# A change to a kernel

A Trainium2 kernel in Tile. Each change is traced through the code before it is run; then its result is given, and at the end why.

## The inputs

From the reference program:

~~~python
D_MODEL = 1024
BATCH = 1
SEQ = 1024
DEPTH = 1
DEC_BATCH = 8
DEC_SEQ = 8
PAST_LEN = 8192
PAGE_SIZE = 128
EPS = 1e-6
POOL_WINDOWS = (2, 4, 8, 16)
N_POOL_GROUPS = len(POOL_WINDOWS)
D_POOL = D_MODEL // 2
POOL_GROUP = D_POOL // N_POOL_GROUPS
POOL_BUF = max(POOL_WINDOWS) - 1
SSM_EXPAND = 2
D_INNER = SSM_EXPAND * D_MODEL
HEAD_DIM = 64
N_HEADS = D_INNER // HEAD_DIM
N_BC_GROUPS = 4
HEADS_PER_GROUP = N_HEADS // N_BC_GROUPS
D_STATE = 128
CONV_W = 4
D_XBC = D_INNER + 2 * N_BC_GROUPS * D_STATE
CHUNK = 128
N_BRANCH = 2
SPLITS = (D_POOL, 2 * D_POOL, 2 * D_POOL + D_INNER, 2 * D_POOL + D_INNER + D_XBC,
          2 * D_POOL + D_INNER + D_XBC + N_HEADS)
IN_COLS = 2 * D_POOL + D_INNER + D_XBC + N_HEADS + N_BRANCH * D_MODEL
kernel_name = "pool_ssd_gated_hybrid_step"
_drawn_inputs = setup_inputs
def setup_inputs(seed: int = 0) -> dict:
    key = jax.random.key(seed)
    ks = jax.random.split(key, 24)
    nrm = lambda k, shape, s: jax.random.normal(k, shape, jnp.float32) * s
    dt0 = jnp.exp(jax.random.uniform(ks[13], (DEPTH, N_HEADS), jnp.float32, np.log(1e-3), np.log(1e-1)))
    return {
        "x_prompt": nrm(ks[0], (BATCH, SEQ, D_MODEL), 1.0),
        "x_sample": nrm(ks[1], (DEC_BATCH, DEC_SEQ, D_MODEL), 1.0),
        "state_pool": nrm(ks[2], (DEPTH, DEC_BATCH, POOL_BUF, D_POOL), 1.0),
        "state_conv": nrm(ks[3], (DEPTH, DEC_BATCH, CONV_W - 1, D_XBC), 1.0),
        "state_ssm": nrm(ks[4], (DEPTH, DEC_BATCH, N_HEADS, HEAD_DIM, D_STATE), 0.5),
        "c_prompt": nrm(ks[5], (BATCH, D_MODEL), 1.0),
        "c_sample": nrm(ks[6], (DEC_BATCH, D_MODEL), 1.0),
        "w_ada": nrm(ks[7], (DEPTH, D_MODEL, 3 * D_MODEL), 0.5 * D_MODEL ** -0.5),
        "b_ada": nrm(ks[8], (DEPTH, 3 * D_MODEL), 0.02),
        "norm_g": 1.0 + nrm(ks[9], (DEPTH, D_MODEL), 0.05),
        "w_in": nrm(ks[10], (DEPTH, D_MODEL, IN_COLS), D_MODEL ** -0.5),
        "conv_w": nrm(ks[11], (DEPTH, CONV_W, D_XBC), CONV_W ** -0.5),
        "conv_b": nrm(ks[12], (DEPTH, D_XBC), 0.02),
        "dt_bias": dt0 + jnp.log(-jnp.expm1(-dt0)),
        "a_log": jnp.log(jax.random.uniform(ks[14], (DEPTH, N_HEADS), jnp.float32, 1.0, 16.0)),
        "d_skip": 1.0 + nrm(ks[15], (DEPTH, N_HEADS), 0.1),
        "ssm_norm_g": 1.0 + nrm(ks[16], (DEPTH, D_INNER), 0.05),
        "pool_w": nrm(ks[17], (DEPTH, N_POOL_GROUPS, POOL_GROUP, POOL_GROUP), POOL_GROUP ** -0.5),
        "pool_scale": 1.0 + nrm(ks[18], (DEPTH, D_POOL), 0.1),
        "w_pool_out": nrm(ks[19], (DEPTH, D_POOL, D_MODEL), D_POOL ** -0.5),
        "w_ssm_out": nrm(ks[20], (DEPTH, D_INNER, D_MODEL), D_INNER ** -0.5),
        "w_o": nrm(ks[21], (DEPTH, D_MODEL, D_MODEL), D_MODEL ** -0.5),
        "final_g": 1.0 + nrm(ks[22], (D_MODEL,), 0.05),
    }
def setup_inputs(seed=0):
    import zlib
    import numpy as np
    out = dict(_drawn_inputs(seed))
    spreads = {}
    factors = {'d_skip': 8.0, 'ssm_norm_g': 7.011, 'pool_scale': 5.987}
    for name, (base, spread) in spreads.items():
        noise = np.random.default_rng([zlib.crc32(name.encode()), seed]).standard_normal(out[name].shape)
        drawn = base * np.exp(spread * noise) if base else spread * noise
        out[name] = __import__('jax').numpy.asarray(drawn.astype(out[name].dtype))
    for name, factor in factors.items():
        out[name] = (out[name] * factor).astype(out[name].dtype)
    return out
~~~

## The kernel

This version passes the check below. Parts that the changes do not touch are left out, as marked.

~~~python
from contextlib import ExitStack
import concourse.bass as bass
import concourse.tile as tile
from concourse import mybir
from concourse.masks import make_identity
from concourse._compat import with_exitstack
F32 = mybir.dt.float32
F32R = mybir.dt.float32r
AF = mybir.ActivationFunctionType
ALU = mybir.AluOpType
PSUM = bass.MemoryType.PSUM
DRAM = bass.MemoryType.DRAM
# ... lines 13 to 17 left out
P = 128
D = 1024
KT = D // P
SEQ = 1024
NB = 8
NS = 64
T = SEQ + NS
DI = 2048
NH = 32
# ... lines 27 to 33 left out
XG = (2, 5, 9)
BLK = tuple((a * 128, min(b * 128, 1088) - a * 128) for a, b in zip((0,) + XG, XG))
GB = ((0, 384), (384, 352), (736, 352))
WINS = (2, 4, 8, 16)
HF, SB = T // 2, T // 4
FAR = 1e30
@with_exitstack
def tile_pool_ssd_step(
    ctx: ExitStack, tc: tile.TileContext,
    x_prompt, x_sample, state_pool, state_conv, state_ssm, c_prompt, c_sample,
    w_ada, b_ada, norm_g, w_in, conv_w, conv_b, dt_bias, a_log, d_skip, ssm_norm_g,
    pool_w, pool_scale, w_pool_out, w_ssm_out, w_o, final_g,
    y_prompt, y_sample, new_pool_p, new_conv_p, new_ssm_p, new_pool_s, new_conv_s, new_ssm_s,
):
    nc = tc.nc
    uid = [0]
    def nm(s):
        uid[0] += 1
        return f"{s}_{uid[0]}"
    cp = ctx.enter_context(tc.tile_pool(name="cp", bufs=1))
    wp = ctx.enter_context(tc.tile_pool(name="wp", bufs=3))
    sm = ctx.enter_context(tc.tile_pool(name="sm", bufs=2))
# ... lines 56 to 58 left out
    kept = []
    def open_(name, bufs, side="left"):
        cm = tc.tile_pool(name=name, bufs=bufs, side=side, reuse_waits="tile")
        kept.append(cm)
        return cm.__enter__()
    def close(n=1):
        for _ in range(n):
            kept.pop().__exit__(None, None, None)
    hp = open_("hp", 8)
    hs = open_("hs", 3)
    pa = open_("pa", 1)
    right = tc.tile_pool(name="tf", bufs=1, side="right", reuse_waits="tile")
# ... lines 71 to 77 left out
    def PB():
        return psB.tile([P, 512], F32, tag="ps", name=nm("ps"))
    def PA():
        return psA.tile([P, 512], F32, tag="mm", name=nm("mm"))
    def const(shape, name, dt=F32):
        return cp.tile(shape, dt, tag=name, name=name)
    load = nc.sync.dma_start
    store_ = nc.scalar.dma_start
    mm = nc.tensor.matmul
    act = nc.scalar.activation
    V = nc.vector
    ident = const([P, P], "ident")
    make_identity(nc, ident)
    blk = const([NS, NB], "blk")
    nc.gpsimd.memset(blk, 1.0)
    nc.gpsimd.affine_select(blk, blk, [[-8, NB]], ALU.is_ge, 0.0, base=0, channel_multiplier=1)
    nc.gpsimd.affine_select(blk, blk, [[8, NB]], ALU.is_ge, 0.0, base=7, channel_multiplier=-1)
    ones = const([P, P], "ones")
    nc.gpsimd.memset(ones, 1.0)
    eps = const([P, 1], "eps")
    nc.gpsimd.memset(eps, EPS)
# ... lines 99 to 104 stand in the diff
    vb = sm.tile([44, P], F32, tag="stc", name="vb", bufs=4)
    store_(vb[0:16, :], b_ada[0, 0:2048].rearrange("(m p) -> m p", p=P))
    store_(vb[16:24, :], norm_g[0].rearrange("(m p) -> m p", p=P))
    store_(vb[24:40, :], ssm_norm_g[0].rearrange("(m p) -> m p", p=P))
    store_(vb[40:44, :], pool_scale[0].rearrange("(m p) -> m p", p=P))
    act(c9, c9, AF.Silu)
    scT = const([P, KT, 32], "scT")
    nc.gpsimd.memset(scT, 0.0)
    ps = PB()
    for k in range(KT):
        nc.tensor.transpose(ps[:, k * 9:k * 9 + 9], c9[:, k * P:(k + 1) * P], ident[:9, :9])
    V.tensor_copy(scT[:, :, 0:9], ps[:, :72].rearrange("p (k b) -> p k b", b=9))
    vT = const([P, 44], "vT")
    ps = PB()
    nc.tensor.transpose(ps[:, :44], vb, ident[:44, :44])
# ... lines 120 to 132 stand in the diff
    def prep(src, nk):
        out = []
        with tc.high_priority(PRI):
            for k0 in range(0, nk, 4):
                raw = raw_()
                load(raw, src[k0 * P:(k0 + 4) * P, :].rearrange("(k p) c -> p k c", p=P))
                out.append(split(raw))
        return out
    def wcols(c0):
        return lambda: prep(w_in[0, :, c0:c0 + P], KT)
    xr = []
    xbig = [Y4(hs, F32), Y4(hs, F32)]
    ss = const([P, 9], "ss")
    rs = const([P, 9], "rs")
    hh_ = [None] * KT
    hl_ = [None] * KT
    def x_load(i):
        n = P if i < 8 else NS
# ... lines 151 to 165 stand in the diff
        c = 0
        for i in range((0, *XG)[g3], XG[g3]):
# ... lines 168 to 177 stand in the diff
    pm, wraw = [None] * 2, {}
    wbig = [Y4(hp, F32), Y4(hp, F32)]
    md = const([P, 16, 9], "md")
    def ada_load(part, k):
        w = wbig[k // 4][:, k % 4, :D] if part == 0 else G((P, D))
        wraw[part, k] = w.rearrange("p (s c) -> p s c", s=2)
        load(wraw[part, k], w_ada[0, k * P:(k + 1) * P, 0:2 * D].rearrange("p (s h c) -> p s h c", s=2, h=2)[:, :, part])
    def ada_mm(part, k):
        if k == 0:
            pm[part] = PB()
        for j in range(4):
            mm(pm[part][32 * j:32 * j + 32, :256], scT[:, k, :], wraw[part, k][:, j // 2, j % 2 * 256:j % 2 * 256 + 256],
               start=(k == 0), stop=(k == KT - 1))
    def ada_end(part):
        mr = pa.tile([P, 256], F32, tag="rawA", name=nm("mr"), bufs=3)
        act(mr, pm[part][:, :256], AF.Copy)
        ps = PB()
# ... lines 195 to 197 left out
        for s in (1, 0):
            m4 = slice(8 * s + 4 * part, 8 * s + 4 * part + 4)
            V.tensor_tensor(md[:, m4].rearrange("p (j i) b -> p j i b", i=2), pv[:, 2 * s:2 * s + 2, :, 0:9],
                            vT[:, m4].rearrange("p (j i) -> p j i", i=2).unsqueeze(3).to_broadcast([P, 2, 2, 9]), ALU.add)
            if s:
                V.tensor_tensor(md[:, m4], md[:, m4],
                                vT[:, 16 + 4 * part:20 + 4 * part].unsqueeze(2).to_broadcast([P, 4, 9]), ALU.mult)
    hb = []
    def h_tile(k, j):
# ... lines 207 to 213 stand in the diff
            hh_[k], hl_[k] = h_tile(k, 0), h_tile(k, 1)
# ... lines 215 to 233 stand in the diff
        for i in traced[len(traced) if begin else line[0]:]:
            if i.engine in engines:
                if i.engine in line[1]:
                    tc.add_manual_dep(i, line[1][i.engine], mybir.DependencyInfo(
                        mybir.DependencyClass.NoSync, mybir.DependencyReason.DATA), reason="in_line")
                line[1][i.engine] = i.name
        line[0] = len(traced)
    def gemm(w, rh, rl, nk, done, blocks=GB):
        for _ in gemm_(w, rh, rl, nk, done, blocks):
            pass
    def gemm_(w, rh, rl, nk, done, blocks=GB):
        for o, n in blocks:
            ps = PA()
            for k in range(nk):
                hi, lo = w[k // 4]
                a, b = hi[:, k % 4, :], lo[:, k % 4, :]
                mm(ps[:, :n], a, rh[k][:, o:o + n], start=(k == 0), stop=False)
                mm(ps[:, :n], a, rl[k][:, o:o + n], start=False, stop=False)
                mm(ps[:, :n], b, rh[k][:, o:o + n], start=False, stop=(k == nk - 1))
# ... lines 253 to 255 left out
    dtb = const([P, 2], "dtb")
    Dv = const([P, 16], "Dv")
    cvT = pa.tile([P, 120], F32, tag="cvT", name="cvT")
    def late_loads():
        va = sm.tile([120, P], F32, tag="stc", name="va", bufs=4)
        load(va[0:96, :], conv_w[0].rearrange("k (m p) -> (k m) p", p=P))
        load(va[96:120, :], conv_b[0].rearrange("(m p) -> m p", p=P))
        V.memset(dtb, 0.0)
        load(dtb[0:NH, 0:1], dt_bias[0].rearrange("(h o) -> h o", o=1))
        dk = sm.tile([16, 2], F32, tag="rsm", name="dk")
        load(dk, d_skip[0].rearrange("(m h) -> m h", h=2))
        yield
        dx = sm.tile([16, 2, 64], F32, tag="stc", name="dx", bufs=4)
        V.tensor_copy(dx, dk.unsqueeze(2).to_broadcast([16, 2, 64]))
        ps = PB()
        nc.tensor.transpose(ps[:, :120], va, ident[:120, :120])
        nc.tensor.transpose(ps[:, 120:136], dx.rearrange("m h r -> m (h r)"), ident[:16, :16])
        V.tensor_copy(cvT, ps[:, :120])
        V.tensor_copy(Dv, ps[:, 120:136])
    def dram(name, shape, dt=F32):
        return dr.tile(list(shape), dt, tag=name, name=name)
    acs_d, E_d, dts_d = dram("acs_d", [9, NH, P]), dram("E_d", [NH, NS]), dram("dts_d", [P, T])
# ... lines 278 to 286 left out
    def behind(engine, n=0):
        of = (i for i in reversed(nc.cur_bb.bb.instructions) if i.engine == engine)
        for _ in range(n):
            next(of)
        return tc.issue_after(next(of))
    def splits():
# ... lines 293 to 296 left out
        def paced():
            return highs[min(made[0] + 3, len(highs) - 1)]
        def begin(n):
            raws[n] = gas[0].tile([P, 4, P], F32, tag="pw", name=nm("pw"), bufs=2)
            with tc.issue_after(paced()):
                store_(raws[n], jobs[n][0].rearrange("(k p) c -> p k c", p=P))
        def halve(n):
            raw, gain = raws[n], jobs[n][1]
            hi = gas[0].tile([P, 4, P], F32R, tag="ph", name=nm("ph"), bufs=1)
            with tc.issue_after(paced()):
                if gain is not None:
                    for k in range(4):
                        act(raw[:, k], raw[:, k], AF.Copy, scale=vT[:, gain + k:gain + k + 1])
                act(hi, raw, AF.Copy)
                store_(jobs[n][2][:, 0], hi.bitcast(F32))
            nc.gpsimd.tensor_tensor(raw.bitcast(F32R), raw, hi.bitcast(F32), ALU.subtract)
        def end(n):
            with behind(mybir.EngineType.SP):
                load(jobs[n][2][:, 1], raws.pop(n))
        at = {}
        for n in range(len(jobs)):
            for f, step in ((end, 5), (begin, 0), (halve, 3)):
                at.setdefault(n * 17 // 5 + step, []).append((f, n))
# ... lines 320 to 326 left out
    def ready(d):
        def ws():
            with tc.high_priority(PRI):
                hi, lo = wtiles()
                load(hi.bitcast(F32), d[:, 0])
                load(lo.bitcast(F32), d[:, 1])
            return [(hi, lo)]
        return ws
    S2, S1, S3 = [None] * 4, [None] * 4, [None] * 4
    def a_part(i, j):
        sl = lambda s: slice(HF * i + SB * s, HF * i + SB * s + SB)
        return lambda k, s: (hh_[4 * j + k][:, sl(s)], hl_[4 * j + k][:, sl(s)])
    def s_part(lst):
        return lambda k, s: (lst[k][:, 0, SB * s:SB * s + SB], lst[k][:, 1, SB * s:SB * s + SB])
    def s4_part(k, s):
        sl = slice(HF + SB * s, HF + SB * s + SB)
        return hh_[k][:, sl], hl_[k][:, sl]
    def combine():
        L_, R_ = slice(0, HF), slice(HF, T)
        big = []
        def parts(src, hi, lo, gps):
            act(hi, src, AF.Copy)
            (nc.gpsimd if gps else V).tensor_tensor(lo, src, hi.bitcast(F32), ALU.subtract)
        def part(lst, k, src, gps=False):
            if lst is S1:
                lst[k] = (hs.tile([P, 2, HF], F32R, tag="sq", name="S1", bufs=1) if k == 3 else R((P, 2, HF), F32R))
            else:
                if k == 0:
                    big.append(Y4(hs).rearrange("p k (j n) -> p k j n", j=2))
                lst[k] = big[-1][:, k]
            parts(src, lst[k][:, 0], lst[k][:, 1], gps)
        for k in range(4):
            a, b = tf[k], tf[k + 4]
            V.tensor_tensor(b[:, R_], a[:, R_], b[:, R_], ALU.add)
            V.tensor_tensor(a[:, R_], a[:, L_], a[:, R_], ALU.subtract)
            V.tensor_tensor(a[:, L_], b[:, R_], a[:, L_], ALU.subtract)
            part(S2, k, a[:, L_])
        for k in range(4):
            part(S3, k, tf[k][:, R_])
        for k in range(4):
            a, b = tf[k], tf[k + 4]
# ... lines 368 to 374 stand in the diff
            with tc.high_priority(pri):
                raws = []
                for j in range(2):
                    r = pa.tile([P, 4, 2, P], F32, tag="rawA", name=nm("rawA"), bufs=3)
                    rows_ = w_in[0, j * 512:(j + 1) * 512]
                    if c1 == c0 + P:
                        load(r, rows_[:, c0:c0 + 2 * P].rearrange("(k p) (t c) -> p k t c", p=P, c=P))
                    else:
                        for t, c in enumerate((c0, c1)):
                            load(r[:, :, t], rows_[:, c:c + P].rearrange("(k p) c -> p k c", p=P))
                    raws.append(r)
            b11, b12, b21, b22 = raws[0][:, :, 0], raws[0][:, :, 1], raws[1][:, :, 0], raws[1][:, :, 1]
# ... lines 387 to 393 stand in the diff
            def steps():
                t3, t2 = raw_(), raw_()
                diff(t3, b22, b12)
                yield
# ... lines 398 to 404 stand in the diff
                yield
                diff(b12, b12, b11)
                add(b12)
                if not early:
                    add(b21)
                    diff(t2, t2, b21, eng=nc.gpsimd)
# ... lines 411 to 419 stand in the diff
    def product(w, A, use):
        for s in range(2):
            turn[0] ^= 1
            p = (PA if turn[0] else PB)()[:, :SB]
            for k in range(4):
                hi, lo = w[0][:, k], w[1][:, k]
                ah, al = A(k, s)
                mm(p, hi, ah, start=(k == 0), stop=False)
                mm(p, hi, al, start=False, stop=False)
                mm(p, lo, ah, start=False, stop=(k == 3))
            with tc.high_priority(PRI):
                use(s, p)
    def strassen(w, d0, d1, early=False):
        def tmp(tag):
            return pa.tile([P, 2, SB], F32, tag=tag, name=nm(tag))
        def add(x, y):
            return lambda s, p: V.tensor_tensor(y[:, s], x[:, s], p, ALU.add)
# ... lines 437 to 442 left out
        def fourth(s, p):
            out(d1, HF, u3, c2)(s, p)
            add(u2, u2)(s, p)
        s1, u2, u3, c2 = tmp("s1"), tmp("u2"), tmp("u3"), tmp("c2")
        if early:
            def fifth(s, p):
                out(d0, HF, s1, u3, ALU.subtract)(s, u3[:, s])
                out(d1, HF, s1, c2)(s, p)
                add(u2, u2)(s, p)
            product(w[0], a_part(0, 0), lambda s, p: act(s1[:, s], p, AF.Copy))
            yield
            product(w[1], a_part(0, 1), out(d0, 0, s1, c2))
            yield
            product(w[2], a_part(1, 1), lambda s, p: act(u3[:, s], p, AF.Copy))
            yield
            product(w[3], s_part(S2), add(s1, u2))
            yield
            product(w[4], s_part(S3), add(u2, s1))
# ... lines 461 to 463 left out
            product(w[6], s4_part, out(d1, 0, u2, u2))
            return
        product(w[0], a_part(0, 0), lambda s, p: act(s1[:, s], p, AF.Copy))
        yield
        product(w[1], s_part(S2), add(s1, u2))
        yield
        product(w[2], s_part(S3), add(u2, u3))
# ... lines 471 to 473 left out
        product(w[4], a_part(0, 1), out(d0, 0, s1, s1))
        yield
        product(w[5], a_part(1, 1), out(d0, HF, u3, u3, ALU.subtract))
        yield
        product(w[6], s4_part, out(d1, 0, u2, u2))
    def pair(c0, c1, f0, f1, pri=PRI, early=False):
        def run(w):
            w, prep = w
            prep_q.remove(prep)
            for _ in prep:
                pass
            its = [f0, f1]
            for n, _ in enumerate(strassen(w, *[next(it) for it in its], early)):
# ... lines 487 to 490 left out
            for it in its:
                next(it, None)
            later.extend(its)
        get_w = pair_w(c0, c1, pri, early)
        def ws():
            w = get_w()
            for it in (f0, f1):
                next(it)
# ... lines 499 to 501 left out
    def step():
        while later:
            if next(later[0], later) is not later:
                return
            later.pop(0)
    def between(n):
        with behind(mybir.EngineType.DVE):
            if n != 3:
                step()
            if n in (3, 4, 5) and prep_q:
                next(prep_q[0], None)
            while n == 6 and later:
                step()
    def to_dram(func, dst):
        yield
        def done(o, n, comb, buf):
            s = (o % HF) // SB
            comb(buf[:, s])
            act(buf[:, s], buf[:, s], func)
            if s:
                store_(dst[:, o + n - HF:o + n], buf.rearrange("p s n -> p (s n)"))
        yield done
    def dt_w():
# ... lines 525 to 542 stand in the diff
        return gas[0].tile(list(shape), F32, tag="GA", name=nm("GA"), bufs=7)
    def small(shape, tag, bufs):
        return gas[0].tile(list(shape), F32, tag=tag, name=nm(tag), bufs=bufs)
    yp_ = [None] * 4
    def u_unit(gi):
        L = gi + 1
        stp = sm.tile([120, P], F32, tag="stc", name=nm("stp"), bufs=4)
        load(stp, state_pool[0, :, :, gi * P:(gi + 1) * P].rearrange("b t c -> (b t) c"))
# ... lines 551 to 554 left out
        us = small([P, NB, 23], "us", 1)
# ... lines 556 to 562 left out
        ps = PB()
        nc.tensor.transpose(ps[:, :120], stp, ident[:120, :120])
        V.tensor_copy(us[:, :, 0:15], ps[:, :120].rearrange("p (b t) -> p b t", t=15))
        u64 = sm.tile([P, NB, 8], F32, tag="rsm", name=nm("u64"))
# ... lines 567 to 571 left out
        ab = [GA([P, T]) for _ in range(2)]
        for l in range(L):
            st = 1 << l
            o0 = 2 * st - 1
            b = ab[l % 2]
            bv = small([P, NB, 23], "bv", 2)
            V.tensor_tensor(b[:, o0:15 + SEQ], a[:, o0:15 + SEQ], a[:, o0 - st:15 + SEQ - st], ALU.add)
            V.tensor_tensor(bv[:, :, o0:], av[:, :, o0:], av[:, :, o0 - st:23 - st], ALU.add)
# ... lines 580 to 584 left out
        V.scalar_tensor_tensor(d[:, :SEQ], a[:, 15:15 + SEQ], 1.0 / wn, up[:, 15:15 + SEQ], ALU.mult, ALU.subtract)
        e = sm.tile([P, 15], F32, tag="edge", name=nm("edge"), bufs=1)
        V.tensor_tensor(e[:, :wn - 1], a[:, 15:15 + wn - 1], rc[:, :wn - 1], ALU.mult)
        V.tensor_tensor(d[:, :wn - 1], e[:, :wn - 1], up[:, 15:15 + wn - 1], ALU.subtract)
        V.scalar_tensor_tensor(d[:, SEQ:].rearrange("p (b t) -> p b t", t=8), av[:, :, 15:], 1.0 / wn,
                               us[:, :, 15:], ALU.mult, ALU.subtract)
        yield 1
        yield 1
        ps = PB()
# ... lines 594 to 598 left out
        store_(new_pool_p[0, 0, :, gi * P:(gi + 1) * P], o15)
        store_(new_pool_s[0, :, 7:15, gi * P:(gi + 1) * P], o64)
        y = up[:, :T]
        for o, n in BLK:
            ps = PB()
            mm(ps[:, :n], pwt, d[:, o:o + n], start=True, stop=True)
            act(y[:, o:o + n], ps[:, :n], AF.Copy, scale=pscl[:, gi:gi + 1])
        yp_[gi] = y
        yield 1
    def zp_unit(gi):
        yield
        sz = GA([P, T])
        def done(o, n, comb, buf):
            comb(sz[:, o:o + n])
            act(sz[:, o:o + n], sz[:, o:o + n], AF.Silu)
        yield done
        yield
        V.tensor_tensor(sz, yp_[gi], sz, ALU.mult)
        store_(yp_d[:, gi], sz)
        yield 1
    def first():
        ET = mybir.EngineType
        every = (ET.PE, ET.Activation, ET.DVE, ET.Pool, ET.SP)
        in_line(every, True)
        raws = {}
        def w_load(t, j):
            raws[t, j] = raw_()
            c = C_G + D + t * P
            load(raws[t, j], w_in[0, j * 512:(j + 1) * 512, c:c + P].rearrange("(k p) c -> p k c", p=P))
        w = {}
# ... lines 629 to 724 stand in the diff
        load(stc, state_conv[0, :, :, mc * P:(mc + 1) * P].rearrange("b t c -> (b t) c"))
        yield
        rp = GA([P, CW_])
        seg = rp[:, SEQ + 3:CW_].rearrange("p (b t) -> p b t", t=11)
        V.memset(rp[:, 0:3], 0.0)
        ps = PB()
# ... lines 731 to 744 left out
        act(d[:, :n], rp[:, 0:n], AF.Identity, scale=cvT[:, mc:mc + 1], bias=cvT[:, 96 + mc:97 + mc])
        yield
        for k in range(1, 4):
            V.scalar_tensor_tensor(d[:, :n], rp[:, k:k + n], cvT[:, 24 * k + mc:24 * k + mc + 1], d[:, :n],
                                   ALU.mult, ALU.add)
            if k < 3:
                yield 1
        s64 = sm.tile([P, NB, 8], F32, tag="rsm", name=nm("s64"))
        act(d[:, :SEQ], d[:, :SEQ], AF.Silu)
        act(s64, d[:, SEQ + 3:CW_].rearrange("p (b t) -> p b t", t=11)[:, :, 0:8], AF.Silu)
        store_(dst[:, :SEQ], d[:, :SEQ])
        store_(dst[:, SEQ:], s64.rearrange("p b t -> p (b t)"))
        ps = PB()
# ... lines 758 to 760 left out
        store_(new_conv_p[0, 0, :, mc * P:(mc + 1) * P], o27[0:3])
        store_(new_conv_s[0, :, :, mc * P:(mc + 1) * P], o27[3:27])
        yield 1
    gate_d = dram("gate_d", [NB + 1, D])
    sel9 = const([P, NB + 1], "sel9")
# ... lines 766 to 768 left out
    def gate_unit(half):
        c = slice(2 * D + half * 512, 2 * D + half * 512 + 512)
        def ws():
            out = []
            for j in range(4):
                w = GA([P, 2, 512])
                load(w, w_ada[0, 2 * j * P:(2 * j + 2) * P, c].rearrange("(k p) c -> p k c", p=P))
                out.append(w)
            return out
        def run(w):
            bg = GA([P, 512])[:NB + 1]
            load(bg, b_ada[0, c].partition_broadcast(NB + 1))
            pg = PB()
            for kk in range(2):
                for r in range(4):
                    k = 4 * kk + r
                    mm(pg[32 * r:32 * r + 32, :], scT[:, k, :], w[k // 2][:, k % 2], start=(kk == 0), stop=(kk == 1))
            gs = pa.tile([P, 512], F32, tag="c2", name=nm("gs"))
            act(gs, pg, AF.Copy)
            yield
            ps = PB()
            mm(ps[:NB + 1, :], sel9, gs, start=True, stop=True)
            V.tensor_tensor(bg, ps[:NB + 1, :], bg, ALU.add)
            store_(gate_d[:, half * 512:half * 512 + 512], bg)
        return (ws, run)
    H0B = 4
    def dt_end():
# ... lines 796 to 798 left out
        nc.gpsimd.affine_select(maskS, maskS, [[8, NB], [1, 8]], ALU.is_ge, 0.0, base=0, channel_multiplier=-1)
        nc.gpsimd.affine_select(maskS, maskS, [[-8, NB], [0, 8]], ALU.is_ge, 0.0, base=0, channel_multiplier=1)
        nc.gpsimd.tensor_copy(blkS.rearrange("p (b i) -> p b i", i=8), blk.unsqueeze(2).to_broadcast([NS, NB, 8]))
# ... lines 802 to 805 left out
        s1 = sp.tile([P, NS], F32, tag="bt", name="s1", bufs=2)
        load(s0, dts_d[:, :SEQ])
        load(s1, dts_d[:, SEQ:])
# ... lines 809 to 816 left out
        for c0 in (0, 4, 8):
            ps = PB()
# ... lines 819 to 821 left out
            for c in cs:
                n = P if c < 8 else NS
                nc.tensor.transpose(ps[:n, (c - c0) * P:(c - c0 + 1) * P], s0[:, c * P:c * P + n] if c < 8 else s1, ident)
# ... lines 825 to 831 left out
        act(e, e, AF.Exp, scale=-1.0)
# ... lines 833 to 835 left out
        V.reciprocal(q, q)
        V.tensor_tensor(e, e, q, ALU.mult)
        V.tensor_tensor(s2, e, e, ALU.mult)
        V.tensor_scalar(p, s2, 1.0 / 17, None, ALU.mult)
        yield
        for kk in (15, 13, 11, 9, 7, 5, 3):
            V.scalar_tensor_tensor(p, p, 1.0 / kk, s2, ALU.add, ALU.mult)
            if kk in (11, 5):
                yield
        V.scalar_tensor_tensor(p, p, 1.0, e, ALU.add, ALU.mult)
        dt = dtT.rearrange("p c h -> p (c h)")
        V.scalar_tensor_tensor(dt, p, 2.0, r, ALU.mult, ALU.add)
# ... lines 848 to 874 left out
        ps = PB()
# ... lines 876 to 923 left out
    def spt(shape, tag, bufs, dt=F32):
        return sp.tile(list(shape), dt, tag=tag, name=nm(tag), bufs=bufs)
    def ssd_samples(g):
# ... lines 927 to 944 left out
        px = PB()
# ... lines 946 to 961 left out
        for hf in range(2):
# ... lines 963 to 965 left out
            px = PB()
# ... lines 967 to 1045 left out
    light = zpairs + gpairs
# ... lines 1047 to 1054 left out
    def ckt(shape, tag, bufs=2):
# ... lines 1056 to 1075 left out
    def chunk(g, c):
# ... lines 1077 to 1083 left out
        if c > 0:
            cE = ckt([P, 8, P], "cE")
            act(cE, dec, AF.Exp, scale=-1.0)
# ... lines 1087 to 1091 left out
        px = PB()
        for q in range(4):
            nc.tensor.transpose(px[:, q * P:(q + 1) * P], xb[:, q], ident)
        pbc = PB()
        nc.tensor.transpose(pbc[:, :P], Bf, ident)
        mm(pbc[:, P:2 * P], Bf, Cf, start=True, stop=True)
# ... lines 1098 to 1101 left out
        pxv = px.rearrange("p (h d) -> p h d", d=64)
        heads = slice(8 * g, 8 * g + 8)
        xd = ckt([P, 8, 64], "xd", 2)
        V.tensor_tensor(xd, pxv, dtT[:, c, heads].unsqueeze(2).to_broadcast([P, 8, 64]), ALU.mult)
        xw = ckt([P, 8, 64], "xw", 1)
        V.tensor_tensor(xw, pxv, wdT[:, c, heads].unsqueeze(2).to_broadcast([P, 8, 64]), ALU.mult)
        V.tensor_tensor(dec, dec, pbc[:, P:2 * P].unsqueeze(1).to_broadcast([P, 8, P]), ALU.mult)
        if c > 0:
            V.tensor_tensor(cE, cE, pbc[:, 2 * P:3 * P].unsqueeze(1).to_broadcast([P, 8, P]), ALU.mult)
        xD = ckt([P, 4, P], "xD")
        for q in range(4):
            act(xD[:, q], xb[:, q], AF.Copy, scale=Dv[:, 4 * g + q:4 * g + q + 1])
        yield
        if c == 0:
            yh[g], yl[g] = [Y4(hs if g % 2 else hp) for _ in range(2)]
        pu = PB()
        mm(pu, bt, xw.rearrange("p h d -> p (h d)"), start=True, stop=True)
# ... lines 1119 to 1122 left out
        else:
            nc.gpsimd.tensor_tensor(hn.rearrange("p (h d) -> p h d", d=64), hst[g].rearrange("p (h d) -> p h d", d=64),
                                    Elb[:, c, heads].unsqueeze(2).to_broadcast([P, 8, 64]), ALU.mult)
# ... lines 1126 to 1130 left out
        if c == NC - 1:
            pt = PB()
# ... lines 1133 to 1136 left out
            store_(new_ssm_p[0, 0, 8 * g:8 * g + 8].rearrange("(q h) p n -> (h p) q n", h=2), fo)
    def p_split():
# ... lines 1139 to 1147 left out
        for gi in range(4):
            y = pl[:, gi].bitcast(F32)
            (nc.gpsimd if gi % 2 == 0 else V).tensor_tensor(pl[:, gi], y, ph[:, gi].bitcast(F32), ALU.subtract)
# ... lines 1151 to 1153 left out
    def run_units(units, ahead=1, beside=None):
        pend = {}
        widx = [i for i, u in enumerate(units) if u[0] is not None]
        nxt = 0
        done_w = 0
        for i, (pf, run) in enumerate(units):
            if pf is not None:
                while nxt < len(widx) and nxt <= done_w + ahead:
                    pend[widx[nxt]] = units[widx[nxt]][0]()
# ... lines 1163 to 1165 left out
                for _ in it or ():
                    if beside is not None:
# ... lines 1168 to 1172 left out
    def plain(f):
        return (None, lambda w: f())
    def weave(main, side):
        out, j = [], 0
        for i, u in enumerate(main):
            out.append(u)
# ... lines 1179 to 1182 left out
    def to_conv():
# ... lines 1184 to 1186 left out
        gas.append(right.__enter__())
    def to_ssd():
# ... lines 1189 to 1192 left out
        right_all.append(sd_cm)
        def one(shape, name):
            return sd.tile(shape, F32, tag=name, name=name, bufs=1)
        mask, maskS, blkS = one([P, P], "mask"), one([NS, NB, 8], "maskS"), one([NS, NS], "blkS")
        dtT, acT, wdT = one([P, 9, NH], "dtT"), one([P, 9, NH], "acT"), one([P, 9, NH], "wdT")
        wd3, blk3, Elb = one([96, 2, NH], "wd3"), one([96, 4], "blk3"), one([P, NC, NH], "Elb")
        right = tc.tile_pool(name="sp", bufs=2, side="right", reuse_waits="tile")
        sp = right.__enter__()
        dt_steps.append(dt_end())
        next(dt_steps[0])
# ... lines 1203 to 1212 stand in the diff
    units.append(plain(to_ssd))
    acc = [None] * 8
    yh, yl = [None] * NG, [None] * NG
    run_units(units, 1, lambda: next(pre, None))
    side = iter([it for g in range(NG) for it in [ssd_samples(g)] * SSTEPS])
    due, made_ = [0.0], [0]
    FIRST = 14
    def samples_beside():
        due[0] += 1
        if due[0] == 7 * LAST - 4:
            with behind(mybir.EngineType.SP):
                next(p_in)
        if due[0] == 7 * LAST - 3:
            with behind(mybir.EngineType.SP):
                first_g.append(R())
                load(first_g[0], gp_d[0])
                first_ws[0] = ready(wp_d[0])()
        if due[0] == 7 * LAST - 2:
            next(p_in)
            with behind(mybir.EngineType.SP):
                next(seq[1])
                first_ws[1] = ready(wp_d[1])()
                next(seq[2])
        if due[0] == 7 * LAST - 1:
            with behind(mybir.EngineType.Activation):
                next(seq[0])
        if due[0] == 7 * LAST:
            with behind(mybir.EngineType.DVE):
                next(p_in)
        if due[0] <= FIRST:
            with behind(mybir.EngineType.DVE), behind(mybir.EngineType.Activation), behind(mybir.EngineType.PE):
                next(dt_steps[0], None)
            return
        while made_[0] < (due[0] - FIRST) * 4 * SSTEPS / (7 * LAST - FIRST - SPARE):
# ... lines 1247 to 1249 left out
            next(next(side, iter(())), None)
    SPARE = 7
    def to_chunks():
# ... lines 1253 to 1256 left out
        right_all.append(right)
        seq.extend(chunk(g, c) for g in range(NG) for c in range(NC))
        next(seq[0])
# ... lines 1260 to 1262 left out
    run_units(light[-LAST:], 1, samples_beside)
    for it in side:
        next(it, None)
    if not seq:
        to_chunks()
    for _ in p_in:
        pass
# ... lines 1270 to 1274 left out
    def P_unit(m):
        def run(w):
            if m == 0:
                sg = first_g[0]
            else:
                sg = R()
                with behind(mybir.EngineType.SP):
                    load(sg, gp_d[m])
            def done(o, n, ps):
                V.tensor_tensor(sg[:, o:o + n], ps[:, :n], sg[:, o:o + n], ALU.mult)
            yield from gemm_(w, ph_, pl_, 4, done)
            store_(m1_d[m], sg)
        return (ready(wp_d[m]), run)
    def S_unit(g, m, done):
        def run(w):
            rh = [yh[g][:, q] for q in range(4)]
            rl = [yl[g][:, q] for q in range(4)]
            yield from gemm_(w, rh, rl, 4, done(m))
        return (ready(ws_d[g][m]), run)
    def s_done(m):
        if acc[m] is None:
# ... lines 1296 to 1303 left out
    for m in range(8):
        prods.append(P_unit(m))
# ... lines 1306 to 1309 left out
    def pieces():
        ws = first_ws
        nxt = len(ws)
        for i, (pf, run) in enumerate(prods):
# ... lines 1314 to 1318 left out
    wo_d = [dram(f"wo{k}", [P, 2, D]) for k in range(8)]
    def wo_splits():
        raws = {}
        for n in range(18):
# ... lines 1323 to 1328 left out
            if n < 16:
                hi = ck.tile([P, 512], F32R, tag="ph", name=nm("ph"), bufs=1)
                act(hi, raws[n], AF.Copy)
                store_(wo_d[n // 2][:, 0, n % 2 * 512:n % 2 * 512 + 512], hi.bitcast(F32))
                nc.gpsimd.tensor_tensor(raws[n].bitcast(F32R), raws[n], hi.bitcast(F32), ALU.subtract)
# ... lines 1334 to 1337 left out
    def products(t):
        nonlocal made
        while made < RATE * t:
            next(pc_, None)
            made += 1
# ... lines 1343 to 1345 left out
    for _ in range(FRONT):
# ... lines 1347 to 1367 left out
        for _ in it:
# ... lines 1369 to 1381 left out
    ps = PB()
# ... lines 1383 to 1398 left out
    def wo_prep(k, mem):
        if k < 4:
            hi, lo = w4[0][:, k, :D], w4[1][:, k, :D]
        else:
            hi, lo = mem((P, D), F32R), mem((P, D), F32R)
# ... lines 1404 to 1406 left out
    def m_split(k, mem):
        sh = sm.tile([P, P], F32R, tag="stc", name=nm("sh"), bufs=4)
# ... lines 1409 to 1416 left out
        hi, lo = mem((P, SEQ), F32R), mem((P, SEQ), F32R)
# ... lines 1418 to 1424 left out
        for j, ps in enumerate(rstd):
# ... lines 1426 to 1455 left out
    slots = [y[:, q] for y in y4 for q in range(4)]
    def late(shape, dt=F32R):
# ... lines 1458 to 1495 left out
        act(xs_, gsm, AF.Square, accum_out=sso[:, 8:9])
        yield
        ps = PB()
# ... lines 1499 to 1505 left out
    for i in range(8):
        if i > 0:
            next(sample, None)
        xt = M((P, D))
# ... lines 1510 to 1515 left out
        rl = sso[:, i:i + 1]
# ... lines 1517 to 1554 left out
def kernel(**inputs):
# ... lines 1556 to 1560 left out
    for name in _INS:
        a = _np.ascontiguousarray(inputs[name])
        arrays[f"in_{name}"] = a
        args.append(nc.dram_tensor(f"in_{name}", a.shape, mybir.dt.from_np(a.dtype), kind="ExternalInput").ap())
    for i, (shape, dtype) in enumerate(_OUTS):
        dt = mybir.dt.from_np(_np.dtype(dtype))
        args.append(nc.dram_tensor(f"out_{i}", shape, dt, kind="ExternalOutput").ap())
# ... lines 1568 to 1571 left out
~~~

## The check

Each version is built for the chip and then run in the instruction-level simulator with its race detector on. The run must end, and the outputs must be finite and agree with the reference within bounds. A version can fail by a data race, a semaphore race, a deadlock, NaN or inf, wrong values, a read of memory that it has not written, or a refusal by the build. The simulator fills memory that was never written with NaN and refuses most reads of bytes that still belong to an earlier tile. Tile gives a tile its slot at its first write; tiles of one tag take their slots in the order in which the code first writes them, while other ready work may be reordered; a deadlock over slots is found when the kernel is built. The race detector takes semaphore waits and drains, with what follows from them, as order. Queue order serves between TensorE's matmuls and transposes, except in the row-tile case below; on another engine it does not order a compute instruction's write after an earlier compute instruction's read, whatever the distance. It also counts as data races, when nothing orders them, two engines on one PSUM bank and 32-partition quadrant, reads included; two matmuls from different row tiles of one tiling mode into one bank and quadrant; and two Pool instructions in which different Q7 cores both read or both write the same 16 partitions, the cores being counted from each operand's start partition. A wait on an engine's compute instruction covers its earlier compute instructions. Most reads of SBUF or PSUM bytes last written under another tensor's name are refused, padding included.

## Change 1, to the kernel above

~~~diff
--- before.py
+++ after.py
@@ -99,6 +99,8 @@
     rc = const([P, 15], "rc")
     for t in range(15):
         nc.gpsimd.memset(rc[:, t:t + 1], 1.0 / (t + 1))
+    act(rc[:, 0:1], eps, AF.Silu)
+    nc.gpsimd.memset(rc[:, 0:1], 1.0)
     c9 = R([NB + 1, D])
     store_(c9[0:1, :], c_prompt)
     store_(c9[1:NB + 1, :], c_sample)
@@ -120,13 +122,13 @@
     V.tensor_copy(vT, ps[:, :44])
     V.tensor_scalar(vT[:, 8:16], vT[:, 8:16], 1.0, None, ALU.add)
     pscl = vT[:, 40:44]
-    def split(raw, kept=None, ncols=P):
+    def split(raw, kept=None, ncols=P, eng=None):
         hi = wp.tile([P, 4, P], F32R, tag="whi", name=nm("whi"), bufs=4)
         lo = wp.tile([P, 4, P], F32R, tag="wlo", name=nm("wlo"), bufs=4)
         ins = act(hi[:, :, :ncols], raw[:, :, :ncols], AF.Copy)
         if kept is not None:
             kept.append(ins.ins)
-        nc.gpsimd.tensor_tensor(lo[:, :, :ncols], raw[:, :, :ncols], hi[:, :, :ncols].bitcast(F32), ALU.subtract)
+        (eng or nc.gpsimd).tensor_tensor(lo[:, :, :ncols], raw[:, :, :ncols], hi[:, :, :ncols].bitcast(F32), ALU.subtract)
         return hi, lo
     def raw_(shape=(P, 4, P)):
         return pa.tile(list(shape), F32, tag="raw", name=nm("raw"), bufs=RAW)
@@ -151,15 +153,23 @@
         xt = R([P, D]) if i == 8 else xbig[i // 4][:, i % 4, :D]
         load(xt[:n], x_prompt[0, i * P:(i + 1) * P, :] if i < 8 else x_sample.rearrange("b t d -> (b t) d"))
         xr.append((xt, n))
-    def x_norm(i):
+    def x_square(i, eng):
         xt, n = xr[i]
         sqj = pa.tile([P, D], F32, tag="rawA", name=nm("sqj"), bufs=3)
-        act(sqj[:n], xt[:n], AF.Square, accum_out=ss[:n, i:i + 1])
-        act(rs[:n, i:i + 1], ss[:n, i:i + 1], AF.Sqrt, bias=eps[:n], scale=1.0 / D)
-        V.reciprocal(rs[:n, i:i + 1], rs[:n, i:i + 1])
-        V.tensor_scalar(xt[:n], xt[:n], rs[:n, i:i + 1], None, ALU.mult)
+        if eng is V:
+            V.scalar_tensor_tensor(sqj[:n], xt[:n], 1.0, xt[:n], ALU.mult, ALU.mult, accum_out=ss[:n, i:i + 1])
+        else:
+            act(sqj[:n], xt[:n], AF.Square, accum_out=ss[:n, i:i + 1])
+    def x_root(a, b):
+        n = xr[a][1]
+        act(rs[:n, a:b], ss[:n, a:b], AF.Sqrt, bias=eps[:n], scale=1.0 / D)
+    def x_unit(a, b):
+        n = xr[a][1]
+        V.reciprocal(rs[:n, a:b], rs[:n, a:b])
+        for i in range(a, b):
+            V.tensor_scalar(xr[i][0][:n], xr[i][0][:n], rs[:n, i:i + 1], None, ALU.mult)
     tf = [None] * KT
-    def x_turn(g3, k, keep=True):
+    def x_turn(g3, k):
         if g3 == 0:
             tf[k] = tfp.tile([P, T], F32, tag="tf", name=nm("tf"), bufs=8)
         px = PB()
@@ -168,10 +178,8 @@
             xt, n = xr[i]
             nc.tensor.transpose(px[:, c:c + n], xt[:n, k * P:(k + 1) * P], ident[:n, :n])
             c += n
-        if not keep:
-            return px
         o = BLK[g3][0]
-        if (k + g3) % 2:
+        if k % 2:
             act(tf[k][:, o:o + c], px[:, :c], AF.Copy)
         else:
             V.tensor_copy(tf[k][:, o:o + c], px[:, :c])
@@ -207,7 +215,7 @@
         if not hb:
             hb.extend(Y4(hp) for _ in range(2))
         return hb[j][:, k] if k < 4 else G((P, T), F32R)
-    def h_make(g3, k, src=None):
+    def h_make(g3, k):
         o, w = BLK[g3]
         e = min(o + w, SEQ) - o
         if hh_[k] is None:
@@ -215,19 +223,18 @@
         t = tf[k][:, o:o + w]
         hi = hh_[k][:, o:o + w]
         sc, sh = md[:, 8 + k], md[:, k]
-        src = t if src is None else src
         if e == w:
             act(hi, t, AF.Identity, scale=sc[:, 0:1], bias=sh[:, 0:1])
-        if e < w and k % 2:
-            act(t[:, :e], src[:, :e], AF.Identity, scale=sc[:, 0:1], bias=sh[:, 0:1])
+        if k % 2:
+            act(t[:, :e], t[:, :e], AF.Identity, scale=sc[:, 0:1], bias=sh[:, 0:1])
         else:
-            V.tensor_scalar(t[:, :e], src[:, :e], sc[:, 0:1], sh[:, 0:1], ALU.mult, ALU.add)
+            V.tensor_scalar(t[:, :e], t[:, :e], sc[:, 0:1], sh[:, 0:1], ALU.mult, ALU.add)
         if e < w:
             ts_ = t[:, e:w].rearrange("p (b i) -> p b i", i=8)
-            V.tensor_tensor(ts_, src[:, e:w].rearrange("p (b i) -> p b i", i=8), sc[:, 1:9].unsqueeze(2).to_broadcast([P, NB, 8]), ALU.mult)
+            V.tensor_tensor(ts_, ts_, sc[:, 1:9].unsqueeze(2).to_broadcast([P, NB, 8]), ALU.mult)
             V.tensor_tensor(ts_, ts_, sh[:, 1:9].unsqueeze(2).to_broadcast([P, NB, 8]), ALU.add)
             act(hi, t, AF.Copy)
-        (nc.gpsimd if k % 2 else V).tensor_tensor(hl_[k][:, o:o + w], t, hi.bitcast(F32), ALU.subtract)
+        V.tensor_tensor(hl_[k][:, o:o + w], t, hi.bitcast(F32), ALU.subtract)
     line = [0, {}]
     def in_line(engines, begin=False):
         traced = nc.cur_bb.bb.instructions
@@ -368,7 +375,7 @@
             V.tensor_tensor(b[:, L_], b[:, L_], a[:, L_], ALU.subtract)
             part(S1, k, b[:, R_])
         for k in range(4):
-            parts(tf[k + 4][:, L_], hh_[k][:, R_], hl_[k][:, R_], True)
+            parts(tf[k + 4][:, L_], hh_[k][:, R_], hl_[k][:, R_], False)
     highs = []
     def pair_w(c0, c1, pri, early):
         def run():
@@ -387,7 +394,7 @@
             w = []
             def add(x):
                 with tc.high_priority(pri):
-                    w.append(split(x, highs))
+                    w.append(split(x, highs, eng=V if early else None))
             def diff(dst, x, y, op=ALU.subtract, eng=V):
                 with tc.high_priority(pri):
                     eng.tensor_tensor(dst, x, y, op)
@@ -398,7 +405,7 @@
                 diff(t2, t3, b11, ALU.add)
                 if early:
                     add(b21)
-                    diff(b21, t2, b21, eng=nc.gpsimd)
+                    diff(b21, t2, b21)
                     add(b21)
                 add(t2)
                 add(t3)
@@ -411,9 +418,17 @@
                     add(t2)
                 add(b22)
                 yield
-            add(b11)
-            prep_q.append(steps())
-            return w, prep_q[-1]
+            st = steps()
+            if early:
+                ET = mybir.EngineType
+                with behind(ET.DVE), behind(ET.Activation):
+                    add(b11)
+                    for _ in st:
+                        pass
+            else:
+                add(b11)
+            prep_q.append(st)
+            return w, st
         return run
     prep_q = []
     turn = [0]
@@ -525,18 +540,18 @@
         raw = pa.tile([P, KT, NH], F32, tag="rawA", name="dtw", bufs=3)
         load(raw, w_in[0, :, C_DT:C_DT + NH].rearrange("(k p) c -> p k c", p=P))
         return raw
-    def dt_unit(w):
-        for i, (o, n) in enumerate(BLK):
-            ps = PA()
-            for kk in range(2):
-                for part in (hh_, hl_):
-                    for r in range(4):
-                        k = 4 * kk + r
-                        mm(ps[32 * r:32 * r + 32, :n], w[:, k, :], part[k][:, o:o + n].bitcast(F32),
-                           start=(kk == 0 and part is hh_), stop=(kk == 1 and part is hl_))
-            s = pa.tile([P, HF], F32, tag=("s1", "u2", "u3")[i], name=nm("dts"))
-            act(s[:, :n], ps[:, :n], AF.Identity, bias=dtb[:, 0:1])
-            store_(dts_d[:, o:o + n], s[:, :n])
+    def dt_block(w, i):
+        o, n = BLK[i]
+        ps = PA()
+        for kk in range(2):
+            for part in (hh_, hl_):
+                for r in range(4):
+                    k = 4 * kk + r
+                    mm(ps[32 * r:32 * r + 32, :n], w[:, k, :], part[k][:, o:o + n].bitcast(F32),
+                       start=(kk == 0 and part is hh_), stop=(kk == 1 and part is hl_))
+        s = pa.tile([P, HF], F32, tag=("s1", "u2", "u3")[i], name=nm("dts"))
+        act(s[:, :n], ps[:, :n], AF.Identity, bias=dtb[:, 0:1])
+        store_(dts_d[:, o:o + n], s[:, :n])
     gas = []
     CW_ = SEQ + 3 + 11 * NB
     def GA(shape):
@@ -629,96 +644,108 @@
         def w_split(t, j):
             w[t, j] = split(raws[t, j])
         banks = {}
-        def products(bi, t, ks):
+        def products(bi, ks):
             o, n = BLK[bi]
-            if (bi, t) not in banks:
-                banks[bi, t] = (PB if (bi, t) in ((1, 1), (2, 0), (2, 1)) else PA)()[:, :n]
-            ps = banks[bi, t]
+            for t in range(2):
+                if (bi, t) not in banks:
+                    banks[bi, t] = (PB if (bi, t) in ((1, 1), (2, 0), (2, 1)) else PA)()[:, :n]
             for k in ks:
-                hi, lo = w[t, k // 4]
-                a, b = hi[:, k % 4, :], lo[:, k % 4, :]
-                rh, rl = hh_[k][:, o:o + n], hl_[k][:, o:o + n]
-                mm(ps, a, rh, start=(k == 0), stop=False)
-                mm(ps, a, rl, start=False, stop=False)
-                mm(ps, b, rh, start=False, stop=(k == KT - 1))
+                for t in range(2):
+                    ps = banks[bi, t]
+                    hi, lo = w[t, k // 4]
+                    a, b = hi[:, k % 4, :], lo[:, k % 4, :]
+                    rh, rl = hh_[k][:, o:o + n], hl_[k][:, o:o + n]
+                    mm(ps, a, rh, start=(k == 0), stop=False)
+                    mm(ps, b, rh, start=False, stop=False)
+                    mm(ps, a, rl, start=False, stop=(k == KT - 1))
         tags = iter(("s1", "u2", "u3", "c2", "s1", "u2"))
         def done(bi, t):
             o, n = BLK[bi]
             buf = pa.tile([P, HF], F32, tag=next(tags), name=nm("g0"))
             act(buf[:, :n], banks[bi, t], AF.Sigmoid)
             store_(gs_d[t][:, o:o + n], buf[:, :n])
-        for i in range(5):
+        for i in range(9):
             x_load(i)
         for k in range(KT):
-            ada_load(0, k)
             if k == KT - 2:
                 w_load(0, 0)
-        w_load(1, 0)
-        for i in range(5, 9):
-            x_load(i)
-        for k in range(6):
+                w_load(1, 0)
+            ada_load(0, k)
+        for k in range(KT):
+            if k == 2:
+                w_load(0, 1)
+                w_load(1, 1)
             ada_load(1, k)
-        w_load(0, 1)
-        x_norm(0)
-        x_norm(1)
+        late = late_loads()
+        next(late)
+        x_square(0, V)
+        x_square(1, V)
+        x_root(0, 2)
+        x_square(2, None)
+        x_unit(0, 2)
+        x_square(3, V)
+        x_root(2, 4)
+        x_square(4, None)
+        x_root(4, 5)
+        x_unit(2, 4)
         for k in range(8):
             x_turn(0, k)
-        for k in range(3):
-            ada_mm(0, k)
-            x_norm(2 + k)
+        x_unit(4, 5)
+        x_square(5, None)
+        x_square(7, V)
+        x_square(6, None)
+        ada_mm(0, 0)
+        for k in range(4):
+            x_turn(1, k)
+        x_root(5, 8)
+        x_unit(5, 8)
+        ada_mm(0, 1)
+        x_square(8, None)
+        x_root(8, 9)
+        for k in range(4, 8):
+            x_turn(1, k)
+        x_unit(8, 9)
+        ada_mm(0, 2)
         ada_mm(0, 3)
         for k in range(4):
-            x_turn(1, k)
+            x_turn(2, k)
         ada_mm(0, 4)
         for k in range(4, 8):
-            x_turn(1, k)
+            x_turn(2, k)
         ada_mm(0, 5)
+        w_split(0, 0)
+        w_split(1, 0)
         ada_mm(0, 6)
-        w_split(0, 0)
         ada_mm(0, 7)
         ada_end(0)
         for k in range(4):
             h_make(0, k)
-        w_split(1, 0)
+        products(0, range(4))
         for k in range(4):
             h_make(1, k)
-        w_load(1, 1)
-        for k in range(6, 8):
-            ada_load(1, k)
-        late = late_loads()
-        next(late)
-        products(0, 0, range(4))
         ada_mm(1, 0)
-        products(0, 1, range(4))
         ada_mm(1, 1)
-        ada_mm(1, 2)
-        for i in range(5, 9):
-            x_norm(i)
-        products(1, 0, range(4))
-        ada_mm(1, 3)
-        ada_mm(1, 4)
-        for k in range(4):
-            h_make(2, k, x_turn(2, k, False))
-        ada_mm(1, 5)
-        products(1, 1, range(4))
-        for k in range(4, 8):
-            x_turn(2, k)
         w_split(0, 1)
         w_split(1, 1)
-        ada_mm(1, 6)
-        ada_mm(1, 7)
+        products(1, range(4))
+        for k in range(4):
+            h_make(2, k)
+        for k in range(2, 8):
+            ada_mm(1, k)
+        products(2, range(2))
         ada_end(1)
-        for t in range(2):
-            products(2, t, range(4))
+        dtw = dt_w()
+        products(2, range(2, 4))
         for bi in range(3):
             for k in range(4, 8):
                 h_make(bi, k)
-            for t in range(2):
-                products(bi, t, range(4, 8))
+        next(late, None)
         for bi in range(3):
+            products(bi, range(4, 8))
             for t in range(2):
                 done(bi, t)
-        next(late, None)
+        for i in range(3):
+            dt_block(dtw, i)
         in_line(every)
     def conv_unit(mc, dst):
         stc = sm.tile([24, P], F32, tag="stc", name=nm("stc"), bufs=4)
@@ -1203,10 +1230,11 @@
     dt_steps = []
     right_all = []
     sd = sp = mask = maskS = blkS = dtT = acT = wdT = wd3 = blk3 = Elb = None
+    def pool_rows():
+        with behind(mybir.EngineType.SP):
+            load(new_pool_s[0, :, 0:7, :], state_pool[0, :, 8:15, :])
     first()
-    units = [(dt_w, dt_unit), plain(combine), plain(to_conv),
-             light[0], gate_unit(0), light[1], gate_unit(1)]
-    units.append(plain(lambda: load(new_pool_s[0, :, 0:7, :], state_pool[0, :, 8:15, :])))
+    units = [plain(combine), plain(to_conv), light[0], gate_unit(0), light[1], gate_unit(1), plain(pool_rows)]
     units += weave(heavy, light[2:-LAST])
     pre = splits()
     units.append(plain(lambda: [None for _ in pre]))
~~~

### Trace

1. The diff, in order.
- `rc`: a Silu ACTIVATE into `rc[:, 0:1]`, then a Pool memset of it.
- `split`: optional engine for `lo`.
- `x_norm` becomes `x_square` / `x_root` / `x_unit` over `ss`, `rs` and rawA tiles.
- `x_turn` always copies to `tf`, and engine parity changes.
- `h_make` loses `src`; odd `k` goes to ACT, `lo` to DVE.
- `combine`: the last parts go to DVE.
- `pair_w`: early preparation runs at once behind DVE and ACT, on DVE.
- `dt_unit` becomes `dt_block`.
- `first()`: new order of loads, matmuls and banks, with dt inside.
- `units`: no dt unit; `pool_rows` sits behind SP.

2. `act(rc[:, 0:1], eps, AF.Silu)` reads `eps`, which `nc.gpsimd.memset(eps, EPS)` filled. Can 3.6e-06-sized junk survive in `rc`? The following memset to 1.0 is a WAW on the same tile between ACT and Pool; Tile tracks it and waits. 1/(0+1) is 1.0, so the value is the old one.

3. Squares. Calls run 0, 1, 2, 3, 4, 5, 7, 6, 8; DVE takes 0, 1, 3, 7. `x_root(0, 2)` follows 0 and 1; `x_root(2, 4)` follows 2 and 3; `x_root(4, 5)` follows 4; `x_root(5, 8)` follows 5, 7, 6; `x_root(8, 9)` follows 8, with n = 64 from `xr[8]`. Every `ss` column is written first, and rows 64..127 of column 8 are never read. On DVE, `(x * 1.0) * x` with `accum_out` must sum along the row. The Trainium skill describes an accumulator output of a Vector op as a second instruction that reads the accumulator; it does not say which operations of this builder accept it or the reduction chosen. Add is the meaning needed, and the ACT form beside it uses the same argument that way. This point stays a small doubt. Both tensor inputs are one tile, so they start in one quadrant.

4. Are the normalized rows ready for each transpose? Blocks: 0 holds tiles 0-1 (256 columns), 1 holds 2-4 (384), 2 holds 5-8 (448, columns 640..1087). `x_unit(0, 2)` precedes `x_turn(0, k)`; `x_unit(2, 4)` and `x_unit(4, 5)` precede `x_turn(1, k)`; `x_unit(5, 8)` and `x_unit(8, 9)` precede `x_turn(2, k)`. All eight `k` are called for all three blocks, so `tf` is full.

5. `h_make`. Blocks 0 and 1 have e = w: `hi` is an affine of `t`, then `t` is overwritten in place on ACT (odd `k`) or DVE, and `lo = t - hi`. Could the in-place write precede the read for `hi`? It is a WAR that Tile tracks. Block 2 has w = 448, e = 384: the sample part is multiplied and added in place, then `hi` copies `t`. Formerly k < 4 read PSUM; now `tf` holds those columns by step 4. `md` for k < 4 comes from `ada_end(0)`, for k >= 4 from `ada_end(1)`; both stand before their users. `lo` on DVE with an F32R output has the form already used in `combine`.

6. SP order: nine x loads, ada(0, 0..5), w(0,0), w(1,0), ada(0, 6..7), ada(1, 0..1), w(0,1), w(1,1), ada(1, 2..7), the late loads, then dtw. `in_line` fixes this, so a slot wait here could close a cycle. The depths of `G`, `R` and `RAW` are left out. If w(0,1) waits for a raw slot, `w_split(0, 0)` frees it; that needs x, ada(0, *) and w(0,0), all ahead on SP. If ada(1, 6) waits for a `G` slot, it is freed by `ada_mm(1, 0)`, which stands after `products(0, range(4))`. Those products need `w[t, 0]`, ada(0, *) and the x loads. Nothing in front of `ada_mm(1, 0)` on PE, ACT or DVE reads a late load: `late_loads` first puts only `V.memset(dtb, 0.0)` on DVE. No cycle in the printed order. The k >= 4 `h_tile` slots are first written after `ada_mm(1, 7)`.

7. PSUM slots. PA: (0,0), (0,1), (1,0) are held, as the old order held them, so psA has at least three. PB: pm[1], then (1,1), (2,0), (2,1), then `ps` of `ada_end(1)`. With five banks all fit. With four, does `ps` wait for ever? `act(mr, pm[part][:, :256], AF.Copy)` is pm[1]'s last reader and comes before the transposes, so `ps` takes pm[1]'s bank. `next(late, None)` now runs while (1,1), (2,0), (2,1) are held and takes the bank `ada_end` used. Four are thus enough. The sizes are left out; eight banks with PA at three leave five, and only an odd split of PB = 3 would fail.

8. Products. For each bank the first matmul is `a, rh` with k = 0 and start; k = 1..7 add; the last is `a, rl` with k = 7 and stop. The order b·rh before a·rl is only a reordered sum. `w[t, 0]` is split before `products(0, range(4))`; `w[t, 1]` before `range(4, 8)`. Four `whi` tiles fill four slots. For `products(2, range(2))`, `h_make(2, 0..3)` is traced earlier. Interleaved t alternates banks, so no start clears another group's bits.

9. dt. `dtw` is written by its load after `mr` of part 1; rawA has three slots, and the earlier ones are released. `dtb` is memset and loaded before `dt_block`. PA slots come back through `done`'s Sigmoid. The `s1`, `u2`, `u3` tiles wait for earlier stores, which depend on nothing later. Each quadrant r starts with its own k = r, part `hh_`, kk = 0. `combine` overwrites `hh_[k][:, R_]` only afterwards, as a tracked WAR.

10. Early preparation. `add(b11)` and every step now run inside `ws()`. Does tracing seven splits with four `whi` slots before the products deadlock? The old `run` also did `for _ in prep: pass` before `strassen`, so all seven were traced ahead there too; the release order w[0], w[1], w[2] matches use, and `behind` only adds edges to instructions already traced. Those are `combine`'s last ones, which hold no `whi` tile. `diff(b21, t2, b21)` in place follows the split's reads by tracked WAR. `prep_q.append(st)` keeps `prep_q.remove(prep)` valid; an exhausted generator ends at once.

11. Prefetch. With dt gone, the first unit with weights is `light[0]`, after `to_conv`; done_w = 0 and ahead = 1 fetch it and gate 0. Gate 0 needs `gas[0]`, appended by `to_conv`. Formerly gate 0 was also fetched at `light[0]` (index 2, done_w = 1), so the GA order holds. `highs` is filled by those splits before any pacing reads it.

12. `pool_rows` writes rows 0:7 of `new_pool_s`; `u_unit` writes 7:15. They are disjoint, and the edge is to an earlier SP instruction.

13. Weighing: no certain fault was found. The riskiest new access is the fifth PB tile in `ada_end(1)`, closed by `act(mr, pm[part][:, :256], AF.Copy)` freeing pm[1]. Remaining doubts are the accumulator output on DVE and the unseen slot counts. The forecast is that the version passes.

Verdict before the run: it passes the check (chance of passing: 83 in 100).

### Result

The version passed the check.

## Why change 1 passed

A near version deadlocked:

~~~text
DeadlockException: Deadlock detected!
Tile raw_14_264 (needed by I-265, InstDMACopy from kernel.py::642) is waiting for a slot of tag 'raw' of pool 'pa' (bufs=3); all of that tag's slots are held by raw_10_254, raw_13_262, raw_9_252.
If the tiles on a line above must be live at the same time, raise bufs= for their tag or give some of them another tag.
  line 1596, in kernel: with tile.TileContext(nc, **TCKW) as tc:
~~~

From that version to this one:

~~~diff
--- before.py
+++ after.py
@@ -679,5 +679,4 @@
         late = late_loads()
         next(late)
-        dtw = dt_w()
         x_square(0, V)
         x_square(1, V)
@@ -736,4 +735,5 @@
         products(2, range(2))
         ada_end(1)
+        dtw = dt_w()
         products(2, range(2, 4))
         for bi in range(3):
~~~

The easiest place to break is the single order that `in_line(every)` puts on SP, together with slots that Tile hands out by first write.

In the near version `dtw = dt_w()` stands right after `next(late)`, before `x_square(0, V)`. Its `rawA` tile therefore precedes every `sqj` in the code, and tiles of one tag are first written in code order. That first write is an SP load, in line behind `w_load(1, 1)`.

The message shows that load stuck: `raw_14` needs a slot of `raw` (`bufs=3`), all held by `raw_9`, `raw_10` and `raw_13`. These are likely the loads of w(0,0), w(1,0) and w(0,1). `w_split(0, 0)` would free one, but its ACTIVATE is in line behind the squares, and the squares wait for `rawA` behind dtw. The ring closes: w(1,1), split, squares, dtw, w(1,1).

In this version dtw follows `ada_end(1)`. All nine `sqj` tiles and both `mr` tiles come before it in `rawA`, so the squares need only SP loads that stand ahead of w(1,1). The splits can run, w(1,1) gets its slot, and dtw's load follows. The rule of first writes comes from the check's text. The slot facts come from the message. The middle links are read from the code.

On a chip. No chip run of this version is shown, and a pass in the simulator leaves that open.

The trace in hindsight. The forecast was right. Steps 6 and 9 decided it: step 6 ordered SP and had `w_split(0, 0)` free the raw slot, and step 9 put dtw's load "after `mr` of part 1". Neither joined the two into the `rawA` ring, and step 13 ranked a PSUM bank as the riskiest access instead.

Step 2 is false in "3.6e-06-sized junk": with the reference's EPS = 1e-6, Silu gives about 5e-7. Step 7 is false in "only an odd split of PB = 3 would fail": four tiles are live at once, so any count below four would fail.

The pass settles the DVE `accum_out` doubt and the slot counts for this build. Steps 6, 7 and 10 leaned on pool depths or lines left out.

To carry over. When a load is moved within a kernel whose queues are held in line, list the tiles of its tag in code order and check that no earlier load on that queue waits for work that needs a later tile of the tag.
